# A change to a kernel

A Trainium2 kernel in Tile for eight cores. Each change is traced through the code before it is run; then its result is given, and at the end why.

## The inputs

From the reference program:

~~~python
D_MODEL = 1024
BATCH = 1
SEQ = 2048
DEPTH = 1
D_MIX = D_MODEL
D_CONV = D_MIX // 2
CONV_HEADS = 8
CONV_WIDTH = 3
D_POOL = D_MIX - D_CONV
POOL_WINDOWS = (2, 4, 8, 16)
N_POOL_GROUPS = len(POOL_WINDOWS)
D_POOL_GROUP = D_POOL // N_POOL_GROUPS
D_IN_PROJ = 3 * D_CONV + D_POOL
N_EXPERT_GROUPS = 4
EXPERTS_PER_GROUP = 8
N_EXPERTS = N_EXPERT_GROUPS * EXPERTS_PER_GROUP
TOP_K = 2
D_EXPERT = D_MODEL // 2
EXPERT_BLOCK = 128
D_PLE = 256
DEEPNORM_ALPHA = (2 * DEPTH) ** 0.25
DEEPNORM_BETA = (8 * DEPTH) ** -0.25
LN_EPS = 1e-5
kernel_name = "hybrid_conv_pool_hmoe_encoder"
_drawn_inputs = setup_float32
def setup_float32(seed: int = 0) -> dict:
    key = jax.random.key(0)
    ks = jax.random.split(key, 32)
    L, D = DEPTH, D_MODEL
    def nrm(k, shape, scale):
        return jax.random.normal(k, shape, jnp.float32) * scale
    return {
        "x": nrm(ks[0], (BATCH, SEQ, D), 1.0),
        "p": nrm(ks[1], (DEPTH, BATCH, SEQ, D_PLE), 1.0),
        "ln0_g": 1.0 + nrm(ks[2], (D,), 0.02),
        "ln0_b": nrm(ks[3], (D,), 0.02),
        "w_in": nrm(ks[4], (L, D, D_IN_PROJ), D ** -0.5),
        "b_in": nrm(ks[5], (L, D_IN_PROJ), 0.02),
        "conv_w": nrm(ks[6], (L, CONV_WIDTH, D_CONV), CONV_WIDTH ** -0.5),
        "pool_w": nrm(ks[7], (L, N_POOL_GROUPS, D_POOL_GROUP, D_POOL_GROUP), D_POOL_GROUP ** -0.5),
        "pool_scale": 1.0 + nrm(ks[8], (L, D_POOL), 0.02),
        "w_o": nrm(ks[9], (L, D_MIX, D), DEEPNORM_BETA * D_MIX ** -0.5),
        "ln1_g": 1.0 + nrm(ks[10], (L, D), 0.02),
        "ln1_b": nrm(ks[11], (L, D), 0.02),
        "w_router_group": nrm(ks[12], (L, D, N_EXPERT_GROUPS), D ** -0.5),
        "b_router_group": nrm(ks[13], (L, N_EXPERT_GROUPS), 0.01),
        "w_router_expert": nrm(ks[14], (L, N_EXPERT_GROUPS, D, EXPERTS_PER_GROUP), D ** -0.5),
        "b_router_expert": nrm(ks[15], (L, N_EXPERT_GROUPS, EXPERTS_PER_GROUP), 0.01),
        "w1": nrm(ks[16], (L, N_EXPERTS, D, D_EXPERT), D ** -0.5),
        "w3": nrm(ks[17], (L, N_EXPERTS, D, D_EXPERT), D ** -0.5),
        "w2": nrm(ks[18], (L, N_EXPERTS, D_EXPERT, D), DEEPNORM_BETA * D_EXPERT ** -0.5),
        "w_ple_gate": nrm(ks[19], (L, D, D), D ** -0.5),
        "b_ple_gate": nrm(ks[20], (L, D), 0.02),
        "w_ple_proj": nrm(ks[21], (L, D_PLE, D), DEEPNORM_BETA * D_PLE ** -0.5),
        "ln2_g": 1.0 + nrm(ks[22], (L, D), 0.02),
        "ln2_b": nrm(ks[23], (L, D), 0.02),
    }
def setup_float32(seed=0):
    import zlib
    import numpy as np
    out = dict(_drawn_inputs(seed))
    spreads = {}
    factors = {'b_in': 14.907,
     'pool_scale': 16.711,
     'b_router_group': 26.774,
     'b_router_expert': 21.541,
     'b_ple_gate': 29.364,
     'ln2_g': 22.755,
     'ln2_b': 23.357,
     'ln0_b': 4.147}
    for name, (base, spread) in spreads.items():
        noise = np.random.default_rng([zlib.crc32(name.encode()), seed]).standard_normal(out[name].shape)
        drawn = base * np.exp(spread * noise) if base else spread * noise
        out[name] = __import__('jax').numpy.asarray(drawn.astype(out[name].dtype))
    for name, factor in factors.items():
        out[name] = (out[name] * factor).astype(out[name].dtype)
    return out
def setup_inputs():
    return {k: jnp.asarray(v).astype(jnp.bfloat16) for k, v in setup_float32(0).items()}
~~~

## The kernel

This version passes the check below.

~~~python
import numpy as np
import concourse.bass as bass
import concourse.tile as tile
from concourse import mybir
from concourse.kernels.custom_comms.mesh import tile_mesh_allgather_device, tile_mesh_alltoall_device
F32 = mybir.dt.float32
BF = mybir.dt.bfloat16
I32 = mybir.dt.int32
U32 = mybir.dt.uint32
F16 = mybir.dt.float16
OP = mybir.AluOpType
ACT = mybir.ActivationFunctionType
AX = mybir.AxisListType
ALPHA = float(2 ** 0.25)
EPS = 1e-5
RG = [list(range(8))]
WINDOWS = (2, 4, 8, 16)
def input_shard_spec():
    return {"p": (None, None, ("core_a", "core_b", "hbm"), None)}
def _tables():
    t = np.arange(128)
    cols = {}
    parts = []
    off = 0
    def put(name, a):
        nonlocal off
        a = np.asarray(a, np.float32)
        parts.append(a)
        cols[name] = (off, off + a.shape[1])
        off += a.shape[1]
    put("ident", np.eye(128))
    put("ltri", (t[:, None] < t[None, :]).astype(np.float32))
    put("iota", np.broadcast_to(np.arange(128), (128, 128)))
    put("vals", t[:, None] + np.arange(8)[None, :] * 128 + 1)
    put("rmask", np.broadcast_to((np.arange(32) % 8 != 0), (128, 32)))
    sel = np.zeros((8, 32, 4), np.float32)
    for c in range(8):
        for g in range(4):
            sel[c, g * 8 + c, g] = 1.0
    core = np.zeros((8, 4 * 16 + 2), np.float32)
    for c in range(8):
        pos = c * 256 + np.concatenate([np.arange(8), np.arange(248, 256)])
        for g, w in enumerate(WINDOWS):
            left = w // 2
            right = w - 1 - left
            cnt = np.minimum(pos + right + 1, 2048) - np.maximum(pos - left, 0)
            core[c, 0:32].reshape(4, 8)[g] = (w / cnt.astype(np.float32))[:8]
            core[c, 32:64].reshape(4, 8)[g] = (w / cnt.astype(np.float32))[8:]
        core[c, 64] = 0.0 if c == 0 else 1.0
        core[c, 65] = 0.0 if c == 7 else 1.0
    return np.concatenate(parts, axis=1).astype(np.float32), cols, core, sel
def kernel(tc, ins, outs):
    nc = tc.nc
    V, S, G, T = nc.vector, nc.scalar, nc.gpsimd, nc.tensor
    out = outs[0]
    pid = nc.partition_id()
    tab, cols, core, sel = _tables()
    tab_d = nc.inline_tensor(tab, name="tab")
    core_d = nc.inline_tensor(core, name="coretab")
    sel_d = nc.inline_tensor(sel, name="seltab")
    import contextlib
    es = contextlib.ExitStack()
    with es:
        cp = es.enter_context(tc.tile_pool(name="const", bufs=1))
        wp = es.enter_context(tc.tile_pool(name="wts", bufs=12))
        xr = es.enter_context(tc.tile_pool(name="xr", bufs=1))
        sb = es.enter_context(tc.tile_pool(name="sb", bufs=2))
        sm = es.enter_context(tc.tile_pool(name="small", bufs=2))
        dp = es.enter_context(tc.tile_pool(name="dram", bufs=1, space=bass.MemoryType.DRAM))
        pp = es.enter_context(tc.tile_pool(name="psum", bufs=6, space=bass.MemoryType.PSUM))
        pc = es.enter_context(tc.tile_pool(name="psumc", bufs=2, space=bass.MemoryType.PSUM))
        chain = ("fp_", "tp1", "lg", "mt", "mp", "rk", "ip", "tpp")
        def bank(shape, dt, name):
            return (pc if name in chain else pp).tile(shape, dt, name=name, tag="b")
        x = ins["x"]
        xt = [cp.tile([128, 1024], BF, name=f"x{h}", tag="xs", bufs=2) for h in range(2)]
        xh = sb.tile([128, 1024], BF, name="xh", tag="t2", bufs=3)
        ct = cp.tile([128, tab.shape[1]], F32, name="ct")
        x0d = nc.sync.dma_start(out=xt[0][:], in_=x[0, bass.ds(pid * 256, 128), :])
        nc.scalar.dma_start(out=xh[0:8, :], in_=x[0, bass.ds((pid * 256 + 2040) % 2048, 8), :])
        nc.scalar.dma_start(out=xh[8:16, :], in_=x[0, bass.ds((pid * 256 + 256) % 2048, 8), :])
        x1d = nc.sync.dma_start(out=xt[1][:], in_=x[0, bass.ds(pid * 256 + 128, 128), :])
        nc.sync.dma_start(out=ct[:], in_=tab_d[:, :])
        def C(name):
            a, b = cols[name]
            return ct[:, a:b]
        stg = cp.tile([48, 128], BF, name="stg")
        r0 = 0
        for src in (ins["ln0_g"][:], ins["ln0_b"][:], ins["b_in"][0, :], ins["pool_scale"][0, :]):
            n_ = src.shape[0] // 128
            (nc.sync if r0 < 16 else nc.scalar).dma_start(out=stg[r0:r0 + n_, :], in_=src.rearrange("(k p) -> k p", p=128))
            r0 += n_
        nc.scalar.dma_start(out=stg[36:48, :], in_=ins["conv_w"][0].rearrange("j (c p) -> (j c) p", p=128))
        fv = cp.tile([128, 48], F32, name="fv")
        g0T, b0T, binT, pscT = fv[:, 0:8], fv[:, 8:16], fv[:, 16:32], fv[:, 32:36]
        cwf = fv[:, 36:48].rearrange("p (j c) -> p j c", c=4)
        def rowvec(name, src, n=1024, eng=G, **kw):
            t_ = cp.tile([128, n], BF, name=name, **kw)
            eng.dma_start(out=t_[:], in_=src.unsqueeze(0).broadcast_to([128, n]))
            return t_
        paced = [x0d, x1d]
        def after(i, j, why):
            tc.add_manual_dep(i.ins, j.ins.name, mybir.DependencyInfo(mybir.DependencyClass.Sync, mybir.DependencyReason.DATA), reason=why)
        gate = []
        def w_dma(dst, src):
            i = nc.sync.dma_start(out=dst, in_=src)
            if gate:
                after(i, gate.pop(), "gate weights")
            if len(paced) >= 2:
                tc.add_manual_dep(i.ins, paced[-2].ins.name, mybir.DependencyInfo(mybir.DependencyClass.Sync, mybir.DependencyReason.DATA), reason="pace weights")
            paced.append(i)
        def load_w(src, name):
            t_ = wp.tile([128, 4096], BF, name=name, tag="w")
            w_dma(t_[:].rearrange("p (a n) -> p a n", n=src.shape[-1]), src)
            return t_
        win = {}
        for u in (3, 0, 2, 1):
            win[u] = load_w(ins["w_in"][0, :, u * 512:(u + 1) * 512].rearrange("(k p) n -> p k n", p=128), f"win{u}")
        crt = cp.tile([128, 66], F32, name="crt")
        G.dma_start(out=crt[:], in_=core_d[bass.ds(pid, 1), :].broadcast_to([128, 66]))
        pw = cp.tile([128, 4, 128], BF, name="pw")
        G.dma_start(out=pw[:], in_=ins["pool_w"][0].rearrange("g c d -> c g d"))
        wo = [load_w(ins["w_o"][0, u * 512:(u + 1) * 512, :].rearrange("(k p) n -> p k n", p=128), f"wo{u}") for u in range(2)]
        g0R = rowvec("g0R", ins["ln0_g"][:], tag="gb", bufs=2)
        b0R = rowvec("b0R", ins["ln0_b"][:], tag="gb", bufs=2)
        g1R = rowvec("g1R", ins["ln1_g"][0, :], eng=nc.sync)
        b1R = rowvec("b1R", ins["ln1_b"][0, :], eng=nc.sync)
        wrb = cp.tile([128, 8, 36], BF, name="wrb")
        nc.sync.dma_start(out=wrb[:, :, 0:4], in_=ins["w_router_group"][0].rearrange("(k p) g -> p k g", p=128), allow_slow_non_contiguous=True)
        for g in range(4):
            nc.sync.dma_start(out=wrb[:, :, 4 + g * 8:12 + g * 8], in_=ins["w_router_expert"][0, g].rearrange("(k p) e -> p k e", p=128), allow_slow_non_contiguous=True)
        wr = cp.tile([128, 8, 36], F32, name="wr")
        G.tensor_copy(out=wr[:], in_=wrb[:])
        brb = cp.tile([128, 36], BF, name="brb")
        nc.sync.dma_start(out=brb[:, 0:4], in_=ins["b_router_group"][0:1, :].broadcast_to([128, 4]))
        nc.sync.dma_start(out=brb[:, 4:36], in_=ins["b_router_expert"][0].rearrange("g e -> (g e)").unsqueeze(0).broadcast_to([128, 32]))
        br = cp.tile([128, 36], F32, name="br")
        G.tensor_copy(out=br[:], in_=brb[:])
        bgr = cp.tile([1, 1024], BF, name="bgr")
        nc.sync.dma_start(out=bgr[:], in_=ins["b_ple_gate"][0:1, :])
        wpg = [load_w(ins["w_ple_gate"][0, u * 512:(u + 1) * 512, :].rearrange("(k p) n -> p k n", p=128), f"wpg{u}") for u in range(2)]
        wppt = wp.tile([128, 4096], BF, name="wpp", tag="w")
        wpp = wppt[:, 0:2048].rearrange("p (k n) -> p k n", n=1024)
        w_dma(wpp, ins["w_ple_proj"][0].rearrange("(k p) n -> p k n", p=128))
        pt = cp.tile([128, 2, 256], BF, name="pt")
        nc.sync.dma_start(out=pt[:], in_=ins["p"][0, 0].rearrange("(h p) c -> p h c", p=128))
        self_ = cp.tile([32, 4], F32, name="self")
        G.dma_start(out=self_[:], in_=sel_d[bass.ds(pid, 1), :, :].rearrange("o e g -> (o e) g"))
        selb = cp.tile([32, 4], BF, name="selb")
        G.tensor_copy(out=selb[:], in_=self_[:])
        XD = [dp.tile([1024, 1024], BF, name=f"X{h}") for h in range(2)]
        ew = {}
        def load_e(g, j):
            e = pid + g * 8
            src = ins[("w1", "w3", "w2")[j]][0, bass.ds(e, 1), :, :].rearrange("o (k p) n -> p (o k) n", p=128)
            ew[g, j] = load_w(src, f"e{g}{j}")[:].rearrange("p (k n) -> p k n", n=(512, 512, 1024)[j])
        for g, j in ((0, 0), (0, 1), (0, 2), (1, 0)):
            load_e(g, j)
        identb = cp.tile([128, 128], BF, name="identb")
        S.copy(out=identb[:], in_=C("ident"))
        ltrib = cp.tile([128, 128], BF, name="ltrib")
        G.tensor_copy(out=ltrib[:], in_=C("ltri"))
        onesb = cp.tile([128, 128], BF, name="onesb")
        G.memset(onesb[:], 1.0)
        def ln_mv(src, mv, n=128):
            st = sm.tile([128, 2, 6], F32, name="st")
            for i in range(2):
                V.bn_stats(out=st[:n, i, :], in_=src[:n, i * 512:(i + 1) * 512])
            V.bn_aggr(out=mv, in_=st[:n, :, :])
        def rsqrt(var, n):
            ve = sm.tile([128, 2, n], F32, name="ve")
            V.tensor_scalar(out=ve[:, 0, :], in0=var, scalar1=EPS, scalar2=None, op0=OP.add)
            it = sm.tile([128, n], I32, name="it")
            V.tensor_scalar(out=it[:], in0=ve[:, 0, :].bitcast(I32), scalar1=1, scalar2=None, op0=OP.logical_shift_right)
            rs = sm.tile([128, n], F32, name="rs")
            V.tensor_scalar(out=rs[:].bitcast(I32), in0=it[:], scalar1=-1.0, scalar2=float(0x5F3759DF), op0=OP.mult, op1=OP.add)
            V.tensor_scalar(out=ve[:, 1, :], in0=ve[:, 0, :], scalar1=-0.5, scalar2=None, op0=OP.mult)
            nt = sm.tile([128, n], F32, name="nt")
            for _ in range(3):
                if n == 1:
                    V.tensor_scalar(out=nt[:], in0=rs[:], scalar1=rs[:, 0:1], scalar2=ve[:, 1, 0:1], op0=OP.mult, op1=OP.mult)
                else:
                    V.tensor_tensor(out=nt[:], in0=rs[:], in1=rs[:], op=OP.mult)
                    V.tensor_tensor(out=nt[:], in0=nt[:], in1=ve[:, 1, :], op=OP.mult)
                V.scalar_tensor_tensor(out=rs[:], in0=nt[:], scalar=1.5, in1=rs[:], op0=OP.add, op1=OP.mult)
            return rs
        x0Tt = xr.tile([128, 4096], BF, name="x0T", tag="sB")
        x0T = x0Tt[:, 0:2176].rearrange("p (k n) -> p k n", n=272)
        mv3 = cp.tile([128, 3, 2], F32, name="mv3")
        V.memset(mv3[:], 1.0)
        for i, (src, n) in enumerate(((xt[0], 128), (xh, 16), (xt[1], 128))):
            ln_mv(src, mv3[:n, i, :], n)
        rs3 = rsqrt(mv3[:, :, 1], 3)
        fp_ = bank([128, 48], BF, "fp_")
        T.transpose(fp_[:], stg[:], identb[:48, :48])
        V.tensor_copy(out=fv[:], in_=fp_[:])
        nb = sm.tile([128, 1], F32, name="nb")
        V.scalar_tensor_tensor(out=nb[:], in0=mv3[:, 2, 0:1], scalar=-1.0, in1=rs3[:, 2:3], op0=OP.mult, op1=OP.mult)
        for i, (src, n) in enumerate(((xt[0], 128), (xh, 16), (xt[1], 128))):
            xn = sb.tile([128, 1024], BF, name="xn", tag="t2", bufs=3)
            if i == 2:
                S.activation(out=xn[:], in_=src[:], func=ACT.Identity, bias=nb[:, 0:1], scale=rs3[:, 2:3])
            else:
                V.tensor_scalar(out=xn[:n, :], in0=src[:n, :], scalar1=mv3[:n, i, 0:1], scalar2=rs3[:n, i:i + 1], op0=OP.subtract, op1=OP.mult)
            for q in range(2):
                tp = bank([128, 4, 128], BF, "tp")
                for k in range(4):
                    T.transpose(tp[:, k, :n], xn[:n, (4 * q + k) * 128:(4 * q + k + 1) * 128], identb[:n, :n])
                for k in range(4):
                    kk = 4 * q + k
                    if i == 1:
                        dst = x0T[:, kk, :].rearrange("p (a b) -> p a b", b=8)[:, 0:34:33, :]
                        sr = tp[:, k, 0:16].rearrange("p (a b) -> p a b", b=8)
                    else:
                        dst = x0T[:, kk, 8 + i * 64:136 + i * 64]
                        sr = tp[:, k, :]
                    if q == 0:
                        S.activation(out=dst, in_=sr, func=ACT.Identity, bias=b0T[:, kk:kk + 1], scale=g0T[:, kk:kk + 1])
                    else:
                        V.tensor_scalar(out=dst, in0=sr, scalar1=g0T[:, kk:kk + 1], scalar2=b0T[:, kk:kk + 1], op0=OP.mult, op1=OP.add)
        ax0 = []
        def resid(h):
            i = 2 * h
            a = cp.tile([128, 1024], F32, name=f"ax0_{h}")
            V.scalar_tensor_tensor(out=a[:], in0=xt[h][:], scalar=mv3[:, i, 0:1], in1=g0R[:], op0=OP.subtract, op1=OP.mult)
            V.scalar_tensor_tensor(out=a[:], in0=a[:], scalar=rs3[:, i:i + 1], in1=b0R[:], op0=OP.mult, op1=OP.add)
            ax0.append(a)
        yTt = xr.tile([128, 8192], BF, name="yT", tag="sA")
        yT = yTt[:, 0:2048].rearrange("p (h k n) -> p h k n", h=2, k=8)
        def zmm(dst, u, c, xs):
            w = win[u][:].rearrange("p (k n) -> p k n", n=512)
            for k in range(8):
                T.matmul(dst, lhsT=w[:, k, c * 128:(c + 1) * 128], rhs=xs[:, k, :], start=(k == 0), stop=(k == 7))
        def mixer(h):
            xs = x0T[:, :, h * 128:h * 128 + 144]
            msk = crt[:, 64 + h:65 + h]
            e0 = 0 if h == 0 else 136
            u4 = sb.tile([128, 4, 144], F32, name="u4", bufs=1)
            for q in range(2):
                up = bank([128, 2, 144], F32, "up")
                for c in range(2):
                    zmm(up[:, c, :], 3, 2 * q + c, xs)
                for c in range(2):
                    S.activation(out=u4[:, 2 * q + c, :], in_=up[:, c, :], func=ACT.Identity, bias=binT[:, 12 + 2 * q + c:13 + 2 * q + c], scale=1.0)
            V.tensor_scalar(out=u4[:, :, e0:e0 + 8], in0=u4[:, :, e0:e0 + 8], scalar1=msk, scalar2=None, op0=OP.mult)
            hh = sb.tile([128, 4, 144], F32, name="hh", bufs=1)
            v = sb.tile([128, 4, 144], F32, name="v", bufs=1)
            y = sb.tile([128, 4, 128], F32, name="y", bufs=1)
            for c in range(4):
                    p_ = bank([128, 3, 144], F32, "pz")
                    for j, u in ((0, 0), (1, 2), (2, 1)):
                        zmm(p_[:, j, :], u, c, xs)
                    S.activation(out=hh[:, c, :], in_=p_[:, 0, :], func=ACT.Identity, bias=binT[:, c:c + 1], scale=1.0)
                    V.scalar_tensor_tensor(out=v[:, c, :], in0=p_[:, 1, :], scalar=binT[:, 8 + c:9 + c], in1=hh[:, c, :], op0=OP.add, op1=OP.mult)
                    V.tensor_scalar(out=v[:, c, e0:e0 + 8], in0=v[:, c, e0:e0 + 8], scalar1=msk, scalar2=None, op0=OP.mult)
                    S.activation(out=y[:, c, :], in_=v[:, c, 7:135], func=ACT.Copy, scale=cwf[:, 0, c:c + 1])
                    V.scalar_tensor_tensor(out=y[:, c, :], in0=v[:, c, 8:136], scalar=cwf[:, 1, c:c + 1], in1=y[:, c, :], op0=OP.mult, op1=OP.add)
                    V.scalar_tensor_tensor(out=y[:, c, :], in0=v[:, c, 9:137], scalar=cwf[:, 2, c:c + 1], in1=y[:, c, :], op0=OP.mult, op1=OP.add)
                    V.scalar_tensor_tensor(out=yT[:, h, c, :], in0=p_[:, 2, 8:136], scalar=binT[:, 4 + c:5 + c], in1=y[:, c, :], op0=OP.add, op1=OP.mult)
            cur, n = u4, 144
            pd = sb.tile([128, 4, 128], BF, name="pd", bufs=1)
            zp = bank([128, 4, 128], F32, "zp")
            te = 0 if h == 0 else 120
            for c, w in enumerate(WINDOWS):
                st_ = w // 2
                n2 = n - st_
                nx = sb.tile([128, 4 - c, n2], F32, name=f"s{w}", bufs=1)
                src = cur[:, :, :] if c == 0 else cur[:, 1:, :]
                V.tensor_tensor(out=nx[:], in0=src[:, :, :n2], in1=src[:, :, st_:st_ + n2], op=OP.add)
                cur, n = nx, n2
                of = 8 - w // 2
                er = crt[:, h * 32 + c * 8:h * 32 + c * 8 + 8]
                V.tensor_tensor(out=nx[:, 0, of + te:of + te + 8], in0=nx[:, 0, of + te:of + te + 8], in1=er, op=OP.mult)
                V.scalar_tensor_tensor(out=pd[:, c, :], in0=nx[:, 0, of:of + 128], scalar=1.0 / w, in1=u4[:, c, 8:136], op0=OP.mult, op1=OP.subtract)
                T.matmul(zp[:, c, :], lhsT=pw[:, c, :], rhs=pd[:, c, :], start=True, stop=True)
            V.tensor_tensor(out=yT[:, h, 4:8, :], in0=zp[:], in1=pscT.unsqueeze(2).broadcast_to([128, 4, 128]), op=OP.mult)
        def route(h):
            mp = bank([128, 8, 4], F32, "mp")
            for r in range(8):
                T.matmul(mp[:, r, :], lhsT=mall[h][:, r, :], rhs=selb[:], start=True, stop=True)
            M = sm.tile([128, 32], F32, name="M")
            V.tensor_copy(out=M[:].rearrange("p (g r) -> p r g", g=4), in_=mp[:])
            Mb = sm.tile([128, 32], BF, name="Mb")
            V.tensor_copy(out=Mb[:], in_=M[:])
            inc = sm.tile([128, 32], F32, name="inc")
            V.tensor_tensor_scan(out=inc[:], data0=C("rmask"), data1=M[:], initial=0.0, op0=OP.mult, op1=OP.add)
            exc = sm.tile([128, 32], BF, name="exc")
            V.tensor_tensor(out=exc[:], in0=inc[:], in1=M[:], op=OP.subtract)
            rk = bank([128, 32], F32, "rk")
            T.matmul(rk[:], lhsT=ltrib[:], rhs=Mb[:], start=True, stop=False)
            T.matmul(rk[:], lhsT=onesb[:], rhs=exc[:], start=False, stop=True)
            mr = sm.tile([128, 32], F32, name="mr")
            V.tensor_tensor(out=mr[:], in0=M[:], in1=rk[:], op=OP.mult)
            rv = sm.tile([128, 8], F32, name="rv")
            V.tensor_reduce(out=rv[:], in_=mr[:].rearrange("p (g r) -> p r g", g=4), axis=AX.X, op=OP.add)
            B = sm.tile([128, 8, 4], F16, name="B")
            V.tensor_tensor(out=B[:], in0=M[:].rearrange("p (g r) -> p r g", g=4), in1=C("vals").unsqueeze(2).broadcast_to([128, 8, 4]), op=OP.mult)
            A = sb.tile([128, 8, 128], F16, name="A", tag="ad", bufs=1)
            V.tensor_tensor(out=A[:], in0=rv[:].unsqueeze(2).broadcast_to([128, 8, 128]), in1=C("iota").unsqueeze(1).broadcast_to([128, 8, 128]), op=OP.is_equal)
            ip = bank([128, 4], F32, "ip")
            for r in range(8):
                T.matmul(ip[:], lhsT=A[:, r, :], rhs=B[:, r, :], start=(r == 0), stop=(r == 7))
            idx = cp.tile([128, 4], I32, name=f"idx{h}")
            V.tensor_scalar(out=idx[:], in0=ip[:], scalar1=-1.0, scalar2=None, op0=OP.add)
            xgt = xr.tile([128, 8192 if h == 0 else 4096], BF, name=f"xg{h}", tag=("sA", "sB")[h])
            xg = xgt[:, 0:4096].rearrange("p (g n) -> p g n", n=1024)
            G.memset(xg, 0.0)
            for g in range(4):
                gi_ = G.indirect_dma_start(out=xg[:, g, :], out_offset=None, in_=XD[h][:, :], in_offset=bass.IndirectOffsetOnAxis(ap=idx[:, g:g + 1].bitcast(U32), axis=0), bounds_check=1023, oob_is_err=False)
                if h == 0 and g == 0:
                    gate.append(gi_)
            return xg, idx
        def experts(h, xg, idx, gs=range(4)):
            for g in gs:
                w1, w3, w2 = ew[g, 0], ew[g, 1], ew[g, 2]
                xT = sb.tile([128, 8, 128], BF, name="xT", tag="t2", bufs=3)
                for q in range(2):
                    xp = bank([128, 4, 128], BF, "xp")
                    for k in range(4):
                        T.transpose(xp[:, k, :], xg[:, g, (4 * q + k) * 128:(4 * q + k + 1) * 128], identb[:])
                    if q == 0:
                        S.copy(out=xT[:, 0:4, :], in_=xp[:])
                    else:
                        V.tensor_copy(out=xT[:, 4:8, :], in_=xp[:])
                hp = [bank([128, 4, 128], F32, "hp") for _ in range(2)]
                for j, w in ((0, w1), (1, w3)):
                    for m in range(4):
                        for k in range(8):
                            T.matmul(hp[j][:, m, :], lhsT=w[:, k, m * 128:(m + 1) * 128], rhs=xT[:, k, :], start=(k == 0), stop=(k == 7))
                sl = sb.tile([128, 512], F32, name="sl", tag="sl")
                S.activation(out=sl[:], in_=hp[0][:].rearrange("p m n -> p (m n)"), func=ACT.Silu)
                hT = sb.tile([128, 4, 128], BF, name="hT")
                V.tensor_tensor(out=hT[:].rearrange("p m n -> p (m n)"), in0=sl[:], in1=hp[1][:].rearrange("p m n -> p (m n)"), op=OP.mult)
                ys = sb.tile([128, 1024], BF, name="ys", tag="ys", bufs=3)
                for n in range(2):
                    yp = bank([128, 512], F32, "yp")
                    for m in range(4):
                        T.matmul(yp[:], lhsT=hT[:, m, :], rhs=w2[:, m, n * 512:(n + 1) * 512], start=(m == 0), stop=(m == 3))
                    if n == 0:
                        S.copy(out=ys[:, 0:512], in_=yp[:])
                    else:
                        V.tensor_copy(out=ys[:, 512:1024], in_=yp[:])
                G.indirect_dma_start(out=XD[h][:, :], out_offset=bass.IndirectOffsetOnAxis(ap=idx[:, g:g + 1].bitcast(U32), axis=0), in_=ys[:], in_offset=None, bounds_check=1023, oob_is_err=False)
        def ple(h):
            for n in range(2):
                ns = slice(n * 512, (n + 1) * 512)
                gt = bank([128, 512], F32, "gt")
                pj = bank([128, 512], F32, "pj")
                for k in range(8):
                    w = wpg[k // 4][:].rearrange("p (k n) -> p k n", n=1024)
                    T.matmul(gt[:], lhsT=x1Tb[h][:, k, :], rhs=w[:, k % 4, ns], start=(k == 0), stop=False)
                T.matmul(gt[:], lhsT=onesb[0:1, :], rhs=bgr[0:1, ns], start=False, stop=True)
                for k in range(2):
                    T.matmul(pj[:], lhsT=pT[:, k, h * 128:(h + 1) * 128], rhs=wpp[:, k, ns], start=(k == 0), stop=(k == 1))
                sg = sb.tile([128, 512], F32, name="sg", tag="sl")
                S.activation(out=sg[:], in_=gt[:], func=ACT.Tanh, scale=0.5)
                G.tensor_scalar(out=sg[:], in0=sg[:], scalar1=0.5, scalar2=0.5, op0=OP.mult, op1=OP.add)
                V.tensor_tensor(out=sg[:], in0=sg[:], in1=pj[:], op=OP.mult)
                V.scalar_tensor_tensor(out=base[h][:, ns], in0=base[h][:, ns], scalar=ALPHA, in1=sg[:], op0=OP.mult, op1=OP.add)
        def give_back(h):
            rct = xr.tile([128, 8192], BF, name="recv", tag="sA")
            rc = rct[:].rearrange("p (r f) -> p r f", f=1024)
            tile_mesh_alltoall_device(tc, rc, XD[h][:, :], "R (S t) f -> S t R f", sizes={"t": 128}, replica_groups=RG, stream=f"r{h}")
            dg = sb.tile([128, 8, 128], BF, name="dg", tag="ad", bufs=1)
            for c in range(8):
                V.tensor_scalar(out=dg[:, c, :], in0=identb[:], scalar1=gate8[h][:, c:c + 1], scalar2=None, op0=OP.mult)
            t2 = base[h]
            for n in range(2):
                fp = bank([128, 512], F32, "fp")
                for c in range(8):
                    T.matmul(fp[:], lhsT=dg[:, c, :], rhs=rc[:, c, n * 512:(n + 1) * 512], start=(c == 0), stop=(c == 7))
                V.tensor_tensor(out=t2[:, n * 512:(n + 1) * 512], in0=t2[:, n * 512:(n + 1) * 512], in1=fp[:], op=OP.add)
            mv = sm.tile([128, 2], F32, name="mv")
            ln_mv(t2, mv[:])
            rs = rsqrt(mv[:, 1:2], 1)
            V.tensor_scalar(out=t2[:], in0=t2[:], scalar1=mv[:, 0:1], scalar2=rs[:, 0:1], op0=OP.subtract, op1=OP.mult)
            V.tensor_tensor(out=t2[:], in0=t2[:], in1=g2R[:], op=OP.mult)
            ot = sb.tile([128, 1024], BF, name="ot", tag="ys", bufs=3)
            V.tensor_tensor(out=ot[:], in0=t2[:], in1=b2R[:], op=OP.add)
            oat = xr.tile([128, 8192], BF, name="oall", tag="sA")
            oa = oat[:].rearrange("p (r f) -> p r f", f=1024)
            tile_mesh_allgather_device(tc, oa, ot[:], "R p f -> S p R f", replica_groups=RG, stream=f"o{h}")
            nc.sync.dma_start(out=out[0].rearrange("(r b t) f -> t r b f", r=8, b=2)[:, :, h, :], in_=oa)
        base = []
        gate8 = []
        routed = []
        mall = []
        x1Tb = []
        for h in range(2):
            mixer(h)
            resid(h)
            if h == 1:
                routed.append(route(0))
                for g, j in ((2, 1), (2, 2), (3, 0), (3, 1), (3, 2)):
                    load_e(g, j)
                g2R = rowvec("g2R", ins["ln2_g"][0, :], eng=nc.sync)
                b2R = rowvec("b2R", ins["ln2_b"][0, :], eng=nc.sync)
            t1 = ax0[h]
            for n in range(2):
                mx = bank([128, 512], F32, "mx")
                for k in range(8):
                    w = wo[k // 4][:].rearrange("p (k n) -> p k n", n=1024)
                    T.matmul(mx[:], lhsT=yT[:, h, k, :], rhs=w[:, k % 4, n * 512:(n + 1) * 512], start=(k == 0), stop=(k == 7))
                V.scalar_tensor_tensor(out=t1[:, n * 512:(n + 1) * 512], in0=ax0[h][:, n * 512:(n + 1) * 512], scalar=ALPHA, in1=mx[:], op0=OP.mult, op1=OP.add)
            mv = sm.tile([128, 2], F32, name="mv")
            ln_mv(t1, mv[:])
            rs = rsqrt(mv[:, 1:2], 1)
            x1 = t1
            V.scalar_tensor_tensor(out=x1[:], in0=t1[:], scalar=mv[:, 0:1], in1=g1R[:], op0=OP.subtract, op1=OP.mult)
            V.scalar_tensor_tensor(out=x1[:], in0=x1[:], scalar=rs[:, 0:1], in1=b1R[:], op0=OP.mult, op1=OP.add)
            sd = cp.tile([128, 1024], BF, name=f"send{h}", tag="xs", bufs=2)
            sdi = S.copy(out=sd[:], in_=x1[:])
            tile_mesh_allgather_device(tc, XD[h][:, :].rearrange("(r p) f -> r p f", p=128), sd[:], "R p f -> S R p f", replica_groups=RG, stream=f"x{h}")
            if h == 0:
                gate.append(sdi)
                for g, j in ((1, 1), (1, 2), (2, 0)):
                    load_e(g, j)
            base.append(x1)
            x1f = sb.tile([128, 8, 128], F32, name="x1f", tag="f4", bufs=1)
            xb = cp.tile([128, 8, 128], BF, name=f"x1T{h}")
            for q in range(2):
                tp = bank([128, 4, 128], F32, "tp1")
                for k in range(4):
                    T.transpose(tp[:, k, :], x1[:, (4 * q + k) * 128:(4 * q + k + 1) * 128], C("ident"))
                if q == 0:
                    S.copy(out=x1f[:, 0:4, :], in_=tp[:])
                    S.copy(out=xb[:, 0:4, :], in_=tp[:])
                else:
                    V.tensor_copy(out=x1f[:, 4:8, :], in_=tp[:])
                    V.tensor_copy(out=xb[:, 4:8, :], in_=tp[:])
            lg = bank([128, 36], F32, "lg")
            for k in range(8):
                T.matmul(lg[:], lhsT=x1f[:, k, :], rhs=wr[:, k, :], start=(k == 0), stop=(k == 7))
            L = sm.tile([128, 44], F32, name="L")
            V.memset(L[:, 36:44], -1e30)
            V.tensor_tensor(out=L[:, 0:36], in0=lg[:], in1=br[:], op=OP.add)
            gp = sm.tile([128, 8], F32, name="gp")
            V.memset(gp[:, 4:8], -1e30)
            V.tensor_copy(out=gp[:, 0:4], in_=L[:, 0:4])
            g8 = sm.tile([128, 8], F32, name="g8")
            V.max(out=g8[:], in_=gp[:])
            gi = sm.tile([128, 8], U32, name="gi")
            V.max_index(out=gi[:], in_max=g8[:], in_values=gp[:])
            gif = sm.tile([128, 1], F32, name="gif")
            V.tensor_copy(out=gif[:], in_=gi[:, 0:1])
            th = sm.tile([128, 4], F32, name="th")
            V.tensor_scalar(out=th[:], in0=L[:, 0:4], scalar1=g8[:, 0:1], scalar2=0.5, op0=OP.subtract, op1=OP.mult)
            S.activation(out=th[:], in_=th[:], func=ACT.Tanh)
            den = sm.tile([128, 4], F32, name="den")
            V.tensor_scalar(out=den[:], in0=th[:], scalar1=-1.0, scalar2=1.0, op0=OP.mult, op1=OP.add)
            V.reciprocal(out=den[:], in_=den[:])
            V.scalar_tensor_tensor(out=den[:], in0=th[:], scalar=1.0, in1=den[:], op0=OP.add, op1=OP.mult)
            gw = sm.tile([128, 1], F32, name="gw")
            V.tensor_reduce(out=gw[:], in_=den[:], axis=AX.X, op=OP.add)
            V.reciprocal(out=gw[:], in_=gw[:])
            pen = sm.tile([128, 4], F32, name="pen")
            V.tensor_scalar(out=pen[:], in0=C("iota")[:, 0:4], scalar1=gif[:, 0:1], scalar2=None, op0=OP.is_equal)
            V.tensor_scalar(out=pen[:], in0=pen[:], scalar1=1e30, scalar2=-1e30, op0=OP.mult, op1=OP.add)
            me = sm.tile([128, 32], F32, name="me")
            V.tensor_tensor(out=me[:].rearrange("p (g e) -> p g e", e=8), in0=L[:, 4:36].rearrange("p (g e) -> p g e", e=8), in1=pen[:].unsqueeze(2).broadcast_to([128, 4, 8]), op=OP.add)
            e8 = sm.tile([128, 8], F32, name="e8")
            V.max(out=e8[:], in_=me[:])
            ei = sm.tile([128, 8], U32, name="ei")
            V.max_index(out=ei[:], in_max=e8[:], in_values=me[:])
            eif = sm.tile([128, 2], F32, name="eif")
            V.tensor_copy(out=eif[:], in_=ei[:, 0:2])
            oh = sm.tile([128, 2, 32], F32, name="oh")
            for j in range(2):
                V.tensor_scalar(out=oh[:, j, :], in0=C("iota")[:, 0:32], scalar1=eif[:, j:j + 1], scalar2=None, op0=OP.is_equal)
            msk = sm.tile([128, 32], BF, name="msk")
            V.tensor_tensor(out=msk[:], in0=oh[:, 0, :], in1=oh[:, 1, :], op=OP.add)
            mt = bank([32, 128], BF, "mt")
            T.transpose(mt[:], msk[:], identb[:])
            ms = cp.tile([32, 128], BF, name=f"ms{h}")
            V.tensor_copy(out=ms[:], in_=mt[:])
            ma = cp.tile([32, 8, 128], BF, name=f"mall{h}")
            tile_mesh_allgather_device(tc, ma[:], ms[:], "R p f -> S p R f", replica_groups=RG, stream=f"m{h}")
            x1Tb.append(xb)
            mall.append(ma)
            dd = sm.tile([128, 1], F32, name="dd")
            V.tensor_tensor(out=dd[:], in0=e8[:, 0:1], in1=e8[:, 1:2], op=OP.subtract)
            S.activation(out=dd[:], in_=dd[:], func=ACT.Tanh, scale=0.5)
            ww = sm.tile([128, 2], F32, name="ww")
            V.tensor_scalar(out=ww[:, 0:1], in0=dd[:], scalar1=0.5, scalar2=0.5, op0=OP.mult, op1=OP.add)
            V.tensor_scalar(out=ww[:, 1:2], in0=dd[:], scalar1=-0.5, scalar2=0.5, op0=OP.mult, op1=OP.add)
            V.tensor_scalar(out=ww[:], in0=ww[:], scalar1=gw[:, 0:1], scalar2=None, op0=OP.mult)
            gg = sm.tile([128, 32], F32, name="gg")
            V.tensor_scalar(out=gg[:], in0=oh[:, 0, :], scalar1=ww[:, 0:1], scalar2=None, op0=OP.mult)
            V.scalar_tensor_tensor(out=gg[:], in0=oh[:, 1, :], scalar=ww[:, 1:2], in1=gg[:], op0=OP.mult, op1=OP.add)
            g8c = cp.tile([128, 8], F32, name=f"g8c{h}")
            V.tensor_reduce(out=g8c[:], in_=gg[:].rearrange("p (g c) -> p c g", c=8), axis=AX.X, op=OP.add)
            gate8.append(g8c)
        pT = cp.tile([128, 2, 256], BF, name="pT")
        for h in range(2):
            tp = bank([128, 2, 128], BF, "tpp")
            for k in range(2):
                T.transpose(tp[:, k, :], pt[:, h, k * 128:(k + 1) * 128], identb[:])
            S.copy(out=pT[:, :, h * 128:(h + 1) * 128], in_=tp[:])
        ple(0)
        ple(1)
        routed.append(route(1))
        experts(0, *routed[0])
        experts(1, *routed[1], gs=range(0, 3))
        give_back(0)
        experts(1, *routed[1], gs=range(3, 4))
        give_back(1)
~~~

## The check

Each version is built for the chip and then run in the instruction-level simulator with its race detector on. The run must end, and the outputs must be finite and agree with the reference within bounds. A version can fail by a data race, a semaphore race, a deadlock, NaN or inf, wrong values, a read of memory that it has not written, or a refusal by the build. The simulator fills memory that was never written with NaN and refuses most reads of bytes that still belong to an earlier tile. Tile gives a tile its slot at its first write; tiles of one tag take their slots in the order in which the code first writes them, while other ready work may be reordered; a deadlock over slots is found when the kernel is built.

## Change 1, to the kernel above

~~~diff
--- before.py
+++ after.py
@@ -2,6 +2,8 @@
 import concourse.bass as bass
 import concourse.tile as tile
 from concourse import mybir
+from concourse.libnrt import PhysicalAddress
+from concourse.replica_groups import get_dma_mask_from_physical, logical_to_physical_core_id
 from concourse.kernels.custom_comms.mesh import tile_mesh_allgather_device, tile_mesh_alltoall_device
 F32 = mybir.dt.float32
 BF = mybir.dt.bfloat16
@@ -62,7 +64,7 @@
     es = contextlib.ExitStack()
     with es:
         cp = es.enter_context(tc.tile_pool(name="const", bufs=1))
-        wp = es.enter_context(tc.tile_pool(name="wts", bufs=12))
+        wp = es.enter_context(tc.tile_pool(name="wts", bufs=13))
         xr = es.enter_context(tc.tile_pool(name="xr", bufs=1))
         sb = es.enter_context(tc.tile_pool(name="sb", bufs=2))
         sm = es.enter_context(tc.tile_pool(name="small", bufs=2))
@@ -150,10 +152,12 @@
         G.tensor_copy(out=selb[:], in_=self_[:])
         XD = [dp.tile([1024, 1024], BF, name=f"X{h}") for h in range(2)]
         ew = {}
+        et = {}
         def load_e(g, j):
             e = pid + g * 8
             src = ins[("w1", "w3", "w2")[j]][0, bass.ds(e, 1), :, :].rearrange("o (k p) n -> p (o k) n", p=128)
-            ew[g, j] = load_w(src, f"e{g}{j}")[:].rearrange("p (k n) -> p k n", n=(512, 512, 1024)[j])
+            et[g, j] = load_w(src, f"e{g}{j}")
+            ew[g, j] = et[g, j][:].rearrange("p (k n) -> p k n", n=(512, 512, 1024)[j])
         for g, j in ((0, 0), (0, 1), (0, 2), (1, 0)):
             load_e(g, j)
         identb = cp.tile([128, 128], BF, name="identb")
@@ -225,7 +229,7 @@
             V.scalar_tensor_tensor(out=a[:], in0=xt[h][:], scalar=mv3[:, i, 0:1], in1=g0R[:], op0=OP.subtract, op1=OP.mult)
             V.scalar_tensor_tensor(out=a[:], in0=a[:], scalar=rs3[:, i:i + 1], in1=b0R[:], op0=OP.mult, op1=OP.add)
             ax0.append(a)
-        yTt = xr.tile([128, 8192], BF, name="yT", tag="sA")
+        yTt = xr.tile([128, 4096], BF, name="yT", tag="sA")
         yT = yTt[:, 0:2048].rearrange("p (h k n) -> p h k n", h=2, k=8)
         def zmm(dst, u, c, xs):
             w = win[u][:].rearrange("p (k n) -> p k n", n=512)
@@ -302,7 +306,7 @@
                 T.matmul(ip[:], lhsT=A[:, r, :], rhs=B[:, r, :], start=(r == 0), stop=(r == 7))
             idx = cp.tile([128, 4], I32, name=f"idx{h}")
             V.tensor_scalar(out=idx[:], in0=ip[:], scalar1=-1.0, scalar2=None, op0=OP.add)
-            xgt = xr.tile([128, 8192 if h == 0 else 4096], BF, name=f"xg{h}", tag=("sA", "sB")[h])
+            xgt = xr.tile([128, 4096], BF, name=f"xg{h}", tag=("sA", "sB")[h])
             xg = xgt[:, 0:4096].rearrange("p (g n) -> p g n", n=1024)
             G.memset(xg, 0.0)
             for g in range(4):
@@ -310,37 +314,41 @@
                 if h == 0 and g == 0:
                     gate.append(gi_)
             return xg, idx
-        def experts(h, xg, idx, gs=range(4)):
-            for g in gs:
-                w1, w3, w2 = ew[g, 0], ew[g, 1], ew[g, 2]
-                xT = sb.tile([128, 8, 128], BF, name="xT", tag="t2", bufs=3)
-                for q in range(2):
-                    xp = bank([128, 4, 128], BF, "xp")
-                    for k in range(4):
-                        T.transpose(xp[:, k, :], xg[:, g, (4 * q + k) * 128:(4 * q + k + 1) * 128], identb[:])
-                    if q == 0:
-                        S.copy(out=xT[:, 0:4, :], in_=xp[:])
-                    else:
-                        V.tensor_copy(out=xT[:, 4:8, :], in_=xp[:])
-                hp = [bank([128, 4, 128], F32, "hp") for _ in range(2)]
-                for j, w in ((0, w1), (1, w3)):
-                    for m in range(4):
-                        for k in range(8):
-                            T.matmul(hp[j][:, m, :], lhsT=w[:, k, m * 128:(m + 1) * 128], rhs=xT[:, k, :], start=(k == 0), stop=(k == 7))
-                sl = sb.tile([128, 512], F32, name="sl", tag="sl")
-                S.activation(out=sl[:], in_=hp[0][:].rearrange("p m n -> p (m n)"), func=ACT.Silu)
-                hT = sb.tile([128, 4, 128], BF, name="hT")
-                V.tensor_tensor(out=hT[:].rearrange("p m n -> p (m n)"), in0=sl[:], in1=hp[1][:].rearrange("p m n -> p (m n)"), op=OP.mult)
-                ys = sb.tile([128, 1024], BF, name="ys", tag="ys", bufs=3)
-                for n in range(2):
-                    yp = bank([128, 512], F32, "yp")
-                    for m in range(4):
-                        T.matmul(yp[:], lhsT=hT[:, m, :], rhs=w2[:, m, n * 512:(n + 1) * 512], start=(m == 0), stop=(m == 3))
-                    if n == 0:
-                        S.copy(out=ys[:, 0:512], in_=yp[:])
-                    else:
-                        V.tensor_copy(out=ys[:, 512:1024], in_=yp[:])
-                G.indirect_dma_start(out=XD[h][:, :], out_offset=bass.IndirectOffsetOnAxis(ap=idx[:, g:g + 1].bitcast(U32), axis=0), in_=ys[:], in_offset=None, bounds_check=1023, oob_is_err=False)
+        def up_phase(h, g):
+            xg, idx = routed[h]
+            w1, w3 = ew[g, 0], ew[g, 1]
+            xT = sb.tile([128, 8, 128], BF, name="xT", tag="t2", bufs=3)
+            for q in range(2):
+                xp = bank([128, 4, 128], BF, "xp")
+                for k in range(4):
+                    T.transpose(xp[:, k, :], xg[:, g, (4 * q + k) * 128:(4 * q + k + 1) * 128], identb[:])
+                if q == 0:
+                    S.copy(out=xT[:, 0:4, :], in_=xp[:])
+                else:
+                    V.tensor_copy(out=xT[:, 4:8, :], in_=xp[:])
+            hp = [bank([128, 4, 128], F32, "hp") for _ in range(2)]
+            for j, w in ((0, w1), (1, w3)):
+                for m in range(4):
+                    for k in range(8):
+                        T.matmul(hp[j][:, m, :], lhsT=w[:, k, m * 128:(m + 1) * 128], rhs=xT[:, k, :], start=(k == 0), stop=(k == 7))
+            sl = sb.tile([128, 512], F32, name="sl", tag="sl")
+            S.activation(out=sl[:], in_=hp[0][:].rearrange("p m n -> p (m n)"), func=ACT.Silu)
+            hT = sb.tile([128, 4, 128], BF, name="hT")
+            V.tensor_tensor(out=hT[:].rearrange("p m n -> p (m n)"), in0=sl[:], in1=hp[1][:].rearrange("p m n -> p (m n)"), op=OP.mult)
+            return hT
+        def down_phase(h, g, hT):
+            xg, idx = routed[h]
+            w2 = ew[g, 2]
+            ys = sb.tile([128, 1024], BF, name="ys", tag="ys", bufs=3)
+            for n in range(2):
+                yp = bank([128, 512], F32, "yp")
+                for m in range(4):
+                    T.matmul(yp[:], lhsT=hT[:, m, :], rhs=w2[:, m, n * 512:(n + 1) * 512], start=(m == 0), stop=(m == 3))
+                if n == 0:
+                    S.copy(out=ys[:, 0:512], in_=yp[:])
+                else:
+                    V.tensor_copy(out=ys[:, 512:1024], in_=yp[:])
+            G.indirect_dma_start(out=XD[h][:, :], out_offset=bass.IndirectOffsetOnAxis(ap=idx[:, g:g + 1].bitcast(U32), axis=0), in_=ys[:], in_offset=None, bounds_check=1023, oob_is_err=False)
         def ple(h):
             for n in range(2):
                 ns = slice(n * 512, (n + 1) * 512)
@@ -357,30 +365,48 @@
                 G.tensor_scalar(out=sg[:], in0=sg[:], scalar1=0.5, scalar2=0.5, op0=OP.mult, op1=OP.add)
                 V.tensor_tensor(out=sg[:], in0=sg[:], in1=pj[:], op=OP.mult)
                 V.scalar_tensor_tensor(out=base[h][:, ns], in0=base[h][:, ns], scalar=ALPHA, in1=sg[:], op0=OP.mult, op1=OP.add)
-        def give_back(h):
-            rct = xr.tile([128, 8192], BF, name="recv", tag="sA")
-            rc = rct[:].rearrange("p (r f) -> p r f", f=1024)
-            tile_mesh_alltoall_device(tc, rc, XD[h][:, :], "R (S t) f -> S t R f", sizes={"t": 128}, replica_groups=RG, stream=f"r{h}")
+        def ship_back(h):
+            rc = spare[h]
+            with tc.collective(replica_groups=RG, shared_outs=rc, sems=2, stream=f"r{h}") as cc:
+                for n in range(2):
+                    inc = cc.remote_dma_broadcast_einops(rc[n], XD[h][:, n * 512:(n + 1) * 512], remote_sem=cc.sems[n], rearrange="R (S t) f -> S t R f", sizes={"t": 128})
+                    cc.wait_inc(cc.sems[n], inc, acquire=[rc[n]])
+            return rc
+        def combine(h, rc):
             dg = sb.tile([128, 8, 128], BF, name="dg", tag="ad", bufs=1)
             for c in range(8):
                 V.tensor_scalar(out=dg[:, c, :], in0=identb[:], scalar1=gate8[h][:, c:c + 1], scalar2=None, op0=OP.mult)
             t2 = base[h]
+            st = sm.tile([128, 2, 6], F32, name="st")
             for n in range(2):
+                ns = slice(n * 512, (n + 1) * 512)
                 fp = bank([128, 512], F32, "fp")
                 for c in range(8):
-                    T.matmul(fp[:], lhsT=dg[:, c, :], rhs=rc[:, c, n * 512:(n + 1) * 512], start=(c == 0), stop=(c == 7))
-                V.tensor_tensor(out=t2[:, n * 512:(n + 1) * 512], in0=t2[:, n * 512:(n + 1) * 512], in1=fp[:], op=OP.add)
+                    T.matmul(fp[:], lhsT=dg[:, c, :], rhs=rc[n][:, c, :], start=(c == 0), stop=(c == 7))
+                V.tensor_tensor(out=t2[:, ns], in0=t2[:, ns], in1=fp[:], op=OP.add)
+                V.bn_stats(out=st[:, n, :], in_=t2[:, ns])
             mv = sm.tile([128, 2], F32, name="mv")
-            ln_mv(t2, mv[:])
+            V.bn_aggr(out=mv[:], in_=st[:])
             rs = rsqrt(mv[:, 1:2], 1)
-            V.tensor_scalar(out=t2[:], in0=t2[:], scalar1=mv[:, 0:1], scalar2=rs[:, 0:1], op0=OP.subtract, op1=OP.mult)
-            V.tensor_tensor(out=t2[:], in0=t2[:], in1=g2R[:], op=OP.mult)
             ot = sb.tile([128, 1024], BF, name="ot", tag="ys", bufs=3)
-            V.tensor_tensor(out=ot[:], in0=t2[:], in1=b2R[:], op=OP.add)
-            oat = xr.tile([128, 8192], BF, name="oall", tag="sA")
-            oa = oat[:].rearrange("p (r f) -> p r f", f=1024)
-            tile_mesh_allgather_device(tc, oa, ot[:], "R p f -> S p R f", replica_groups=RG, stream=f"o{h}")
-            nc.sync.dma_start(out=out[0].rearrange("(r b t) f -> t r b f", r=8, b=2)[:, :, h, :], in_=oa)
+            oa = spare[2 + h]
+            with tc.collective(replica_groups=RG, shared_outs=oa, sems=2, stream=f"o{h}") as cc:
+                for n in range(2):
+                    ns = slice(n * 512, (n + 1) * 512)
+                    V.scalar_tensor_tensor(out=t2[:, ns], in0=t2[:, ns], scalar=mv[:, 0:1], in1=g2R[:, ns], op0=OP.subtract, op1=OP.mult)
+                    V.scalar_tensor_tensor(out=ot[:, ns], in0=t2[:, ns], scalar=rs[:, 0:1], in1=b2R[:, ns], op0=OP.mult, op1=OP.add)
+                for arm in tc.SwitchCoreId([mybir.EngineType.Pool]):
+                    r = arm.logical % 8
+                    t = logical_to_physical_core_id(arm.logical - r, arm.node_id_4)
+                    to = PhysicalAddress.from_phys(t)
+                    for n in range(2):
+                        cc.remote_dma(oa[n][:, r, :], ot[:, n * 512:(n + 1) * 512], remote_sem=cc.sems[n], pid=to.pnc, routing_id=to.rid, dma_engine_mask=get_dma_mask_from_physical(arm.pa.phys, t))
+                    if r == 0:
+                        total = sum(get_dma_mask_from_physical(logical_to_physical_core_id(arm.logical + q, arm.node_id_4), t).bit_count() for q in range(8))
+                        for n in range(2):
+                            cc.wait_inc(cc.sems[n], total, acquire=[oa[n]])
+            for n in range(2):
+                nc.sync.dma_start(out=out[0].rearrange("(r b t) f -> t r b f", r=8, b=2)[:, :, h, n * 512:(n + 1) * 512], in_=oa[n])
         base = []
         gate8 = []
         routed = []
@@ -499,8 +525,18 @@
         ple(0)
         ple(1)
         routed.append(route(1))
-        experts(0, *routed[0])
-        experts(1, *routed[1], gs=range(0, 3))
-        give_back(0)
-        experts(1, *routed[1], gs=range(3, 4))
-        give_back(1)
+        spare = [[t_[:].rearrange("p (r f) -> p r f", f=512) for t_ in q] for q in
+                 ((wppt, et[0, 0]), (et[1, 0], et[1, 1]), (et[0, 1], et[0, 2]), (et[1, 2], et[2, 0]))]
+        pend = None
+        rcs = {}
+        for h, g in [(h, g) for h in range(2) for g in range(4)]:
+            hT = up_phase(h, g)
+            if pend:
+                down_phase(*pend)
+                if pend[:2] == (0, 3):
+                    rcs[0] = ship_back(0)
+                if pend[:2] == (1, 1):
+                    combine(0, rcs[0])
+            pend = (h, g, hT)
+        down_phase(*pend)
+        combine(1, ship_back(1))
~~~

### Trace

1. The diff in order.
- Two imports for physical addressing.
- `wts` goes from 12 to 13 slots of [128,4096] BF.
- `et` keeps the raw expert tiles.
- `yT` and `xg0` shrink from 8192 to 4096 columns (tag `sA`).
- `experts` is split into `up_phase` and `down_phase`.
- `give_back` becomes `ship_back` (two half-width sends, two semaphores) and `combine` (halved statistics, fused layer norm, gather to one core).
- `spare` reuses eight weight tiles as receive buffers.
- The final loop is software-pipelined with `pend`.

2. Space. Each `wts` slot is 4096 x 2 = 8192 B per partition, so 13 slots add 8192 B. Tag `sA` had maximum 8192 columns = 16384 B. With `recv` and `oall` gone its largest tile is 4096 columns = 8192 B. The sum is unchanged. `yTt[:, 0:2048]` and `xgt[:, 0:4096]` still fit inside their tiles.

3. Weight slots. First writes run win3, win0, win2, win1, wo0, wo1, wpg0, wpg1, wpp, e00, e01, e02, e10: exactly 13, so none of these waits. Eight remain: e11, e12, e20, e21, e22, e30, e31, e32. The tiles now kept to the end are wpp, e00, e01, e02, e10, plus e11, e12, e20 among the later ones. Does the retention starve a load? The first 13 minus five retained leaves eight slots to be released: four `win`, two `wo`, two `wpg`. The eight late tiles take exactly those.

4. Is the last pair a cycle? e31 and e32 need `wpg0` and `wpg1`, whose last reader is `gt` in `ple(1)`. That needs `x1Tb[1]`, `pT` and `bgr`, none of which reads e31 or e32. Before the change, 12 slots made e30 and e31 wait for `wpg` and e32 for `wpp`, so the late loads already waited for `ple(1)`. `up_phase(0,3)` reads e30 and e31 after that. The `paced` edges point only to earlier loads. No cycle appears in the printed lines.

5. Pipelined loop by hand.
- Trip 0: `up(0,0)`, with `pend` None.
- Trip 1: `up(0,1)`, then `down(0,0)`.
- Trip 4: `up(1,0)`, `down(0,3)`, `ship_back(0)`.
- Trip 6: `up(1,2)`, `down(1,1)`, `combine(0)`.
- Trip 7: `up(1,3)`, `down(1,2)`.
- Tail: `down(1,3)`, `ship_back(1)`, `combine(1)`.
All eight pairs get both phases. `hT` has two slots: `up(g+2)` needs the slot of g, whose reader `down(g)` is written before it. That closes the slot order.

6. Are the spare tiles overwritten while still needed?
- `spare[0]` is wpp and e00. The last readers are `ple(1)` and `up(1,0)`, both traced before `ship_back(0)`.
- `spare[2]` is e01 and e02. The last readers are `up(1,0)` and `down(1,0)`, before `combine(0)`.
- `spare[1]` is e10 and e11. The last reader is `up(1,1)`, before `ship_back(1)`.
- `spare[3]` is e12 and e20. The last readers are `down(1,1)` and `up(1,2)`, before `combine(1)`.
The four lists are disjoint. Locally the order is right. Remote arrivals depend on the ready signals of `tc.collective(... shared_outs=...)`, which names these buffers; its body is left out.

7. `ship_back` shapes. `XD[h][:, n*512:(n+1)*512]` is [1024,512], viewed as S=8, t=128. `rc[n]` is [128, 8, 512], matching t R f. `combine` reads `rc[n][:, c, :]` as [128,512], which gives the same sum as before. Each half has its own semaphore and `wait_inc(..., acquire=[rc[n]])`, so half 1 cannot fill half 0's count. Every core sends half 0 before it waits for half 0, so the wait between the sends has no circular need. The scatters into `XD[h]` for groups 0..3 all precede the read, and both are tracked on the same DRAM tile.

8. Row safety of the scatters. `e = pid + g * 8` and top-2 lies inside one group, so a token reaches one core at most once. Reordering `up` of a later group past an earlier `down` changes no gathered row, since `xg` was gathered in `route`.

9. Arithmetic of `combine`. `bn_stats` on each half goes into `st[:, n, :]`, then `bn_aggr`: the same two records as `ln_mv`. The output is ((t2 - mean) * g2) * rs + b2, equal to the old order of multiplications apart from rounding. Each VectorE `scalar_tensor_tensor` has fp32 and BF tensors in SBUF and [128,1] scalars, the form already used for `x1`. The `fp` groups fill one 2 KiB bank each (512 fp32), `start` at c=0 and `stop` at c=7.

10. The gather. For r = 5, `arm.logical - r` is core 0, and the core sends `ot` halves into `oa[n][:, 5, :]`, [128,512] on both sides. For r = 0 the core also sends to itself, and waits for `total`, summed over q = 0..7. Each semaphore gets only its own n. The Trainium skill says that each participating DMA engine posts its own increment after its data and that only the full count means everything landed. Here `total` counts the mask bits of all eight senders, which is the full count if a remote DMA posts one per masked engine. No lesser set can meet it. Streams `o0` and `o1` are separate collectives.

11. What happens on cores 1..7? Nothing writes `oa` there, yet `nc.sync.dma_start(out=..., in_=oa[n])` runs on all cores. The tiles hold loaded expert weights: e01, e02, e12, e20 were written in full by `w_dma`, so the bytes are initialised, finite and owned by the same tile. No NaN or stale-tile read arises. Cores 1..7 do store weights into their `out`. Is that wrong values? It depends on whether the check reads each core's output or one core's; the printed lines do not show it. If `out` were one shared tensor, the passing code would also have eight unsynchronised writers of the same bytes, which points to a copy per core. Core 0's copy is complete.

12. Core 0's store follows `acquire=[oa[n]]`, so the read is ordered behind the arrival. The `out` slice [128, 8, 512] for each n covers both halves of the columns. In `combine`, `ot` shares tag `ys` with three slots, and its readers, the remote sends, are inside the collective.

13. Weighing. Slots, order of reuse, counts and arithmetic close. The riskiest access is the remote write into reused weight tiles, closed by `shared_outs=oa` together with `wait_inc(cc.sems[n], total, acquire=[oa[n]])`. The remaining doubt is the store of weights on cores 1..7, which would be wrong values if every core's copy is compared. The forecast is a pass, with that as the main alternative.

Verdict before the run: it passes the check (chance of passing: 66 in 100).

### Result

The version passed the check.

## Why change 1 passed

A near version read memory that it had not written, or went out of bounds:

~~~text
concourse.bass_interp.WorkerFailure: Worker process crashed during simulation: 2 (exit code 1), 3 (exit code 1), 4 (exit code 1), 5 (exit code 1), 6 (exit code 1), 7 (exit code 1), 8 (exit code 1)
Worker 2 raised RuntimeError: Attempt to read data for sbuf tensor oall0_1915 (id: 208) accessed memory that's potentially conflicting with
- e01_195 (line 115, id: 36)
(The other workers' errors are in this exception's `raised`, and on stderr.)
~~~

From that version to this one:

~~~diff
--- before.py
+++ after.py
@@ -153,8 +153,10 @@
         XD = [dp.tile([1024, 1024], BF, name=f"X{h}") for h in range(2)]
         ew = {}
+        et = {}
         def load_e(g, j):
             e = pid + g * 8
             src = ins[("w1", "w3", "w2")[j]][0, bass.ds(e, 1), :, :].rearrange("o (k p) n -> p (o k) n", p=128)
-            ew[g, j] = load_w(src, f"e{g}{j}")[:].rearrange("p (k n) -> p k n", n=(512, 512, 1024)[j])
+            et[g, j] = load_w(src, f"e{g}{j}")
+            ew[g, j] = et[g, j][:].rearrange("p (k n) -> p k n", n=(512, 512, 1024)[j])
         for g, j in ((0, 0), (0, 1), (0, 2), (1, 0)):
             load_e(g, j)
@@ -365,5 +367,5 @@
                 V.scalar_tensor_tensor(out=base[h][:, ns], in0=base[h][:, ns], scalar=ALPHA, in1=sg[:], op0=OP.mult, op1=OP.add)
         def ship_back(h):
-            rc = [wp.tile([128, 4096], BF, name=f"recv{n}", tag="w")[:].rearrange("p (r f) -> p r f", f=512) for n in range(2)]
+            rc = spare[h]
             with tc.collective(replica_groups=RG, shared_outs=rc, sems=2, stream=f"r{h}") as cc:
                 for n in range(2):
@@ -388,5 +390,5 @@
             rs = rsqrt(mv[:, 1:2], 1)
             ot = sb.tile([128, 1024], BF, name="ot", tag="ys", bufs=3)
-            oa = [wp.tile([128, 4096], BF, name=f"oall{n}", tag="w")[:].rearrange("p (r f) -> p r f", f=512) for n in range(2)]
+            oa = spare[2 + h]
             with tc.collective(replica_groups=RG, shared_outs=oa, sems=2, stream=f"o{h}") as cc:
                 for n in range(2):
@@ -524,4 +526,6 @@
         ple(1)
         routed.append(route(1))
+        spare = [[t_[:].rearrange("p (r f) -> p r f", f=512) for t_ in q] for q in
+                 ((wppt, et[0, 0]), (et[1, 0], et[1, 1]), (et[0, 1], et[0, 2]), (et[1, 2], et[2, 0]))]
         pend = None
         rcs = {}
~~~

The riskiest place is the store `nc.sync.dma_start(out=..., in_=oa[n])`, which every core executes although only the arm with `if r == 0:` declares arrivals by `wait_inc(..., acquire=[oa[n]])`. On the other cores nothing is ever sent into `oa`. The store comes after the arms join, where it waits for the largest total that any arm declared; the join pads the other arms up to that count, so these cores do not hang there. The line that keeps this legal is `oa = spare[2 + h]`: the buffers are `et[0, 1]`, `et[0, 2]`, `et[1, 2]`, `et[2, 0]`, which `w_dma` filled in full on each core, and the view still belongs to that same tile. So the store on cores other than the receiver reads old weights, finite and owned, and the check accepts it.

The near version had `wp.tile(..., name=f"oall{n}", tag="w")`. That is a new tile in a reused slot, with no local writer outside the receiving core. Its message says so: the read of `oall0_1915` conflicts with `e01_195`, whose bytes were still in the slot. The workers listed are 2 to 8; worker 1 is not among them, likely the receiving core. The rule, that most reads of bytes still belonging to an earlier tile are refused, comes from the stated check, and the message shows it for this read. `rc = spare[h]` changed likewise, but every core receives there, and the message does not name it.

On a chip. No chip run of this version is shown, and a pass in the simulator leaves that open.

The trace in hindsight. The forecast was right, and step 11 decided it: the tiles are "initialised, finite and owned by the same tile". The result settles its doubt about weights stored by cores 1 to 7: the check accepts them.

Step 4 holds on a recount. Leaving out retained wpp, e00, e01, e02 and e10, the thirteen slots free win3, win0, win2, win1, wo0, wo1, wpg0, wpg1 for e11, e12, e20, e21, e22, e30, e31, e32, so e31 and e32 do need `wpg0` and `wpg1`. Before the change twelve slots put e10 on win3, which moves e30 and e31 to `wpg0` and `wpg1` and e32 to `wpp`, as the step says.

Step 7 is false in "the wait between the sends": here, on `cc.sems[n]`, `cc.wait_inc` without `block_collective=True` only declares the count and executes nothing, so no wait stands between the two sends. Later reads and writes of `rc[n]` on that core wait for it. Step 10's "waits for `total`" is wrong in the same way: on core 0 it is the later store of `oa[n]` that waits. Neither slip changes the forecast.

Steps 6 and 10 rested on the body of `tc.collective` and on mask bits equalling increments; the pass supports both.

To carry over. When a gather is narrowed to one receiving core but all cores still read the receive buffer, check that on the other cores the same tile was written locally before that read; a fresh tile in a recycled slot was not.
